# A change to a kernel

A Trainium2 kernel in raw Bass. Each change is traced through the code before it is run; then its result is given, and at the end why.

## The inputs

From the reference program:

~~~python
D_MODEL = 1024
BATCH = 1
SEQ = 512
DEPTH = 2
MEM_LEN = 256
EPS = 1e-6
SSM_HEADS = 16
SSM_HEAD_DIM = 64
D_SSM = SSM_HEADS * SSM_HEAD_DIM
SSM_GROUPS = 4
SSM_STATE = 128
SSM_CONV = 4
SSM_CHUNK = 128
CONV_CH = D_SSM + 2 * SSM_GROUPS * SSM_STATE
MLA_HEADS = 16
QK_NOPE = 64
QK_ROPE = 32
V_DIM = 64
Q_LORA = 384
KV_LORA = 256
D_ATTN = MLA_HEADS * V_DIM
ROPE_THETA = 10000.0
Q_BLOCK = 128
D_MIX = D_SSM + D_ATTN
_O1 = D_SSM
_O2 = _O1 + CONV_CH
_O3 = _O2 + SSM_HEADS
_O4 = _O3 + Q_LORA
_O5 = _O4 + KV_LORA
D_IN = _O5 + QK_ROPE
IN_SPLITS = (_O1, _O2, _O3, _O4, _O5)
MEM_HEADS = 4
MEM_HEAD_DIM = D_MODEL // MEM_HEADS
D_FF = 2816
FFN_CONV = 3
CTX_LEN = 256
GRID_W = 64
N_MIXERS = 3
HEAD_DIM = 64
N_HEADS = D_MODEL // HEAD_DIM
N_KV_HEADS = max(1, N_HEADS // 4)
NA_WIN_H = 8
NA_WIN_W = 16
NA_QCOLS = 16
NA_KCOLS = NA_QCOLS + NA_WIN_W
SWA_RADIUS = 128
D_FF_2 = ((8 * D_MODEL // 3 + 127) // 128) * 128
CONV_W = 3
RMS_EPS = 1e-6
NEG_INF = -1e30
def setup_inputs(seed=0):
    out = dict(first_inputs(seed))
    for name, value in second_inputs(seed + 1).items():
        if name != "x":
            out[name + "_2"] = value
    return out
def setup_inputs(seed=0):
    import zlib
    import numpy as np
    out = dict(_drawn_inputs(seed))
    spreads = {}
    factors = {'ssm_norm': 3.758,
     'q_norm': 4.401,
     'attn_out_norm': 3.351,
     'norm_mem_q': 8.0,
     'norm_mem_kv': 8.0,
     'norm_ffn': 3.464,
     'ffn_conv_b': 3.363,
     'g_attn_2': 8.0,
     'g_ffn_2': 6.501,
     'na_g_q_2': 8.0,
     'na_g_k_2': 8.0,
     'na_rpb_2': 6.698,
     'swa_g_q_2': 8.0,
     'swa_g_k_2': 8.0,
     'swa_sink_2': 8.0,
     'ffn_conv_b_2': 6.983}
    for name, (base, spread) in spreads.items():
        noise = np.random.default_rng([zlib.crc32(name.encode()), seed]).standard_normal(out[name].shape)
        drawn = base * np.exp(spread * noise) if base else spread * noise
        out[name] = jnp.asarray(drawn.astype(out[name].dtype))
    for name, factor in factors.items():
        out[name] = (out[name] * factor).astype(out[name].dtype)
    return out
~~~

## The kernel

This version passes the check below. Parts that the changes do not touch are left out, as marked.

~~~python
from contextlib import ExitStack
import numpy as np
import concourse.bass as bass
from concourse import mybir
F32 = mybir.dt.float32
F32R = mybir.dt.float32r
I32 = mybir.dt.int32
ALU = mybir.AluOpType
ACT = mybir.ActivationFunctionType
AX = mybir.AxisListType
P = 128
SEQ, CTX, DM = 512, 256, 1024
LAYERS = 2
KD = DM // P
QB = SEQ // P
EPS = 1e-6
SSM_HEADS, SSM_DIM, GROUPS, STATE = 16, 64, 4, 128
PER_GROUP = SSM_HEADS // GROUPS
XBC = (SSM_HEADS * SSM_DIM + 2 * GROUPS * STATE) // P
TAPS = 4
NOPE, ROPE, VD = 64, 32, 64
QL, KVL = 384 // P, 256 // P
MLA_HEADS, PAIRS = 16, 8
MEM = 256
MEM_HEADS = 4
FF = 2816 // P
FTAPS = 3
HEADS, HD, KV_HEADS = 16, 64, 4
# ... lines 29 to 71 left out
    at, tile, split, chunk = {}, 0, 0, 0
# ... lines 73 to 80 left out
def columns():
    at, n = {}, 0
    def add(name, k):
        nonlocal n
        at[name] = n
# ... lines 86 to 92 left out
            add((name, l), k)
    for name, k in (("final_norm", KD), ("sink", HEADS), ("cond", 2 * KD), ("eps", 1), ("half_eps", 1), ("hd_eps", 1), ("inv_freq", 1), ("q_sin", 1), ("k_sin", 1)):
        add(name, k)
    return at, n
CONST_NAMES = ["ident", "ones", "blocks", "causal", "anti", "lower", "rot"]
CONST_AT = {k: i * P for i, k in enumerate(CONST_NAMES)}
COS_AT = len(CONST_NAMES) * P
SIN_AT = COS_AT + SEQ
FOLD_AT = SIN_AT + SEQ
SQUARE = 32
SELECT_AT = FOLD_AT + 2 * P - SQUARE
N_CONST = SELECT_AT + SSM_HEADS
MLA_SCALE = (NOPE + ROPE) ** -0.5
def build(nc, a_stream, a_x, a_mem, a_ctx, a_pos, a_cols, a_const, a_bias, a_mod, a_out):
    L, n_tiles = place_linears()
    COL, n_cols = columns()
    with ExitStack() as stack:
# ... lines 110 to 124 left out
        sq = sb("sq", [P, 4, SEQ])
        conv = sb("conv", [P, 4, SEQ])
        rstd = sb("rstd", [P, SEQ])
        lines = sb("lines", [P, 5, SEQ])
        rope_q, rope_kc, rope_ks, var, std = (lines[:, i, :] for i in range(5))
        quarters = sb("quarters", [P, 4, SEQ])
# ... lines 131 to 159 left out
        conv_parts, const_parts = rounded("conv", [P, 4, SEQ]), rounded("const", [P, N_CONST])
        ps = stack.enter_context(nc.psum_tensor("ps", [P, 8, 512], F32))
        psf = ps[:, :, :].rearrange("p b n -> p (b n)")
        def cut(at, *shape, of=arena):
            n = int(np.prod(shape))
            assert at + n <= ARENA
            v = of[:, at:at + n]
            return v if len(shape) == 1 else v.rearrange(
                "p (" + " ".join("abc"[:len(shape)]) + ") -> p " + " ".join("abc"[:len(shape)]),
                **{k: s for k, s in zip("abc", shape)})
        def cut_parts(at, *shape):
            return cut(at, *shape, of=arena_parts)
        def K(name):
            return const[:, CONST_AT[name]:CONST_AT[name] + P]
        def col(key, i=0):
            return cols[:, bass.ds(COL[key] + i, 1)] if not isinstance(i, int) else cols[:, COL[key] + i:COL[key] + i + 1]
        ident, ones = K("ident"), K("ones")
        xbc = cut(0, XBC, SEQ)
        z = cut(8192, KD, SEQ)
        w_high, w_rest = cut_parts(18432, 2, TILE), cut_parts(20480, 2, TILE)
        small, kpe_turned = cut(12288, SMALL, SEQ), cut(12288 + SMALL * SEQ, SEQ)
        qT = cut(15872, 4, SEQ)
        kT = cut(17920, 4, SEQ)
        vT = cut(19968, 2 * QB, V1)
        dt_raw = small[:, QL + KVL, :]
# ... lines 185 to 191 stand in the diff
            return spare[k // 4][0:16, k % 4, :]
        selectors = const_parts[:, SELECT_AT:SELECT_AT + SSM_HEADS]
        cs_parts = hc_parts[:, 6:8, :].rearrange("p a b -> p (a b)")
# ... lines 195 to 201 stand in the diff
        mod_whole = [spare[1][:, v, :] for v in range(2)]
        mod_both, mod_turned = (spare[1][:, 2 * i:2 * i + 2, :].rearrange("p a b -> p (a b)") for i in range(2))
# ... lines 204 to 235 left out
        S = {}
        for name in ("mem_in", "pos_in", "cols_in", "const_in", "tables_in", "ctx_in", "stored", "tile_used", "lin_free",
                     "sq_ready", "sq_added", "norm_mm", "mixed", "squared_gain", "final_done", "turned_sum", "spread", "var_ready", "std_ready", "newton", "rstd_ready", "normed", "modded",
                     "conv_base", "conv_tap", "xbc_ready", "silu_ready", "glu_ready",
# ... lines 240 to 247 stand in the diff
            S[name] = sem(name)
# ... lines 249 to 252 left out
        def wait(eng, name, value):
            if not isinstance(value, int) or value > 0:
                eng.wait_ge(S[name] if isinstance(name, str) else name, value)
# ... lines 256 to 319 left out
        def squares_act(act, nm, src, ready, chunks=None, before={}):
# ... lines 321 to 332 left out
        def squares_pool(pool, nm, chunks=None):
# ... lines 334 to 341 left out
        def norm_pe(pe, nm, only=None):
            wait(pe, "std_ready", nm.i)
            wait(pe, "var_ready", nm.exact0)
            parts = [(std[:, :nm.w], "sq_added", nm.add0 + nm.adds)] if nm.adds else []
            parts += [(sq[:, k % 4, :nm.w], "sq_ready", nm.sq0 + k + 1) for k in range(nm.adds + bool(nm.adds), nm.n)]
            for n, (part, name, value) in enumerate(parts):
                if only and n not in only:
                    continue
                pe.wait_ge(S[name], value)
                if nm.turned is None:
                    mm = pe.matmul(ps[:, nm.bank, :nm.w], ones, part, start=n == 0, stop=n == len(parts) - 1)
                else:
                    c = nm.columns
                    weights = ones[:, 0:1] if c == 1 else pair_of_ones[:, n, :]
                    for t in range(nm.w // P):
                        at = (n * 4 + t) * c
                        mm = pe.matmul(ps[:, nm.bank, at:at + c], part[:, t * P:(t + 1) * P], weights, start=True, stop=True)
                mm.then_inc(S["norm_mm"], 1)
            assert len(parts) == nm.sums
# ... lines 361 to 372 left out
        def root_act(act, nm):
            if nm.turned is None:
                act.wait_ge(S["norm_mm"], nm.mm0 + nm.sums)
            else:
                act.wait_ge(S["turned_sum"], nm.turned0 + 1)
            wait(act, "rstd_ready", nm.i)
            total, root, half_var, _ = nm.stats()
            act.activation(root, total, ACT.Sqrt, bias=col("eps"), scale=1.0 / nm.features).then_inc(S["std_ready"], 1)
            if nm.exact:
                act.activation(half_var, total, ACT.Identity, bias=col("half_eps"), scale=-0.5 / nm.features)\
                   .then_inc(S["var_ready"], 1)
        def turned_sum_dve(dve, nm):
            dve.wait_ge(S["norm_mm"], nm.mm0 + nm.sums)
            n = QB * nm.columns
            dve.tensor_reduce(sum_t[:, 0:n], ps[:, nm.bank, 0:nm.sums * n].rearrange("p (n t) -> p t n", t=n), AX.X, ALU.add).then_inc(S["turned_sum"], 1)
        def inverse_dve(dve, nm, spread=True, summed=False):
            total, t, half_var, r = nm.stats()
            if nm.turned is not None and nm.columns and not summed:
                turned_sum_dve(dve, nm)
            dve.wait_ge(S["std_ready"], nm.i + 1)
            wait(dve, "normed", nm.normed0)
            dve.reciprocal(r, t).then_inc(S["newton" if nm.exact else "rstd_ready"], 1)
            if nm.exact:
                n0 = 3 * nm.exact0
                dve.wait_ge(S["newton"], n0 + 1)
                dve.tensor_tensor(t, r, r, ALU.mult).then_inc(S["newton"], 1)
                dve.wait_ge(S["newton"], n0 + 2)
                dve.wait_ge(S["var_ready"], nm.exact0 + 1)
                dve.tensor_tensor(t, t, half_var, ALU.mult).then_inc(S["newton"], 1)
                dve.wait_ge(S["newton"], n0 + 3)
                dve.scalar_tensor_tensor(out=r, in0=t, scalar=1.5, in1=r, op0=ALU.add, op1=ALU.mult).then_inc(S["rstd_ready"], 1)
            if nm.turned is None:
                dve.wait_ge(S["rstd_ready"], nm.i + 1)
            elif spread:
                dve.wait_ge(S["spread"], nm.turned0 + 1)
# ... lines 408 to 412 left out
            dve.tensor_tensor(mixed_t[:, :], mixed_t[:, :], sum_t[:, 1:2 * QB:2], ALU.mult).then_inc(S["turned_sum"], 1)
        def scale_dve(dve, nm, src, gain_of, dst, chunks=None, ready=lambda k: ()):
# ... lines 415 to 511 left out
        def first_high(act, lin):
            high(act, lin, 0, 0)
            high(act, lin, 0, 1)
# ... lines 515 to 638 left out
        def linear_each(eng, lin, op, half=None, tail=False, head=1, ahead=0):
# ... lines 640 to 716 left out
        def heads_of(a):
            return slice(a * HD, (a + 1) * HD)
        def att_pe(pe, A, p, half, par, first, last, fill={}):
# ... lines 720 to 769 left out
        def att_dve(dve, A, p, half, par, first, last, then={}):
# ... lines 771 to 799 left out
        def att_act(act, A, p, half, par, first, last, then={}):
# ... lines 801 to 861 left out
            return (l * (PAIRS - FIRST_SPLIT) + p - FIRST_SPLIT) * n + section + 1
# ... lines 863 to 869 stand in the diff
# ... lines 870 to 876 left out
            act.activation(mw_high[section], ring[:, t % RING, slice(*SECTIONS[section])], ACT.Copy).then_inc(S["mw_high"], 1)
# ... lines 878 to 931 left out
        def mla_pe(pe, l):
            units = mla_units(l)
            first = U_MLA[l]
            pe.wait_ge(S["normed"], N[l]["kv"].done)
            pe.wait_ge(S["lin_free"], L["z", l].freed)
            for work in mla_project(pe, l, 0, 0):
# ... lines 938 to 944 stand in the diff
# ... lines 945 to 956 left out
            def values(un, un2):
                pe.wait_ge(S["pt_ready"], un2.at + 1)
                if un.b == 0:
                    pe.wait_ge(S["v_evac"], un.pair + 1)
                    wait(pe, "o_evac", 2 * un.pair)
# ... lines 962 to 1020 left out
                dve.tensor_tensor(edge, edge, K("causal"), ALU.add).then_inc(S["biased"], 1)
# ... lines 1022 to 1030 left out
                dve.tensor_copy(h[:, p, :], ps[:, 2, :]).then_inc(S["o_evac"], 2)
# ... lines 1032 to 1148 left out
        def rope_act(act):
# ... lines 1150 to 1152 left out
            act.activation(sine, red, ACT.Sin).then_inc(S["trig"], 1)
# ... lines 1154 to 1160 stand in the diff
                act.wait_ge(S["dt_a"], a0 + 1)
                act.activation(row_of(1), row_of(0), ACT.Abs).then_inc(S["dt_a"], 1)
                act.wait_ge(S["dt_a"], a0 + 2)
                act.activation(row_of(2), row_of(1), ACT.Exp, scale=-1.0).then_inc(S["dt_a"], 1)
                act.activation(decay_a[:, :], cols[r16, COL["a_log", l]:COL["a_log", l] + 1], ACT.Exp).then_inc(S["dt_a"], 1)
            def log():
                act.wait_ge(S["dt_d"], d0 + 1)
                act.activation(row_of(4), row_of(3), ACT.Ln).then_inc(S["dt_a"], 1)
            def ends():
                act.wait_ge(S["dt_d"], d0 + 14)
                for c in range(QB):
                    end = c * P + P - 1
                    act.activation(row_of(1)[:, c * P:(c + 1) * P], row_of(7)[:, c * P:(c + 1) * P], ACT.Exp, scale=-1.0,
# ... lines 1174 to 1180 stand in the diff
            R = row_of
            dve.wait_ge(S["dt_a"], a0 + 3)
# ... lines 1183 to 1186 left out
            dve.wait_ge(S["dt_a"], a0 + 5)
# ... lines 1188 to 1193 left out
            for c in range(QB):
# ... lines 1195 to 1201 stand in the diff
                for c in range(QB):
                    at = (kind * QB + c) * 16
                    mm = pe.transpose(ps[:, 4, at:at + 16], row_of(row)[:, c * P:(c + 1) * P], ident[r16, 0:16])
            mm.then_inc(S["tcol"], 1)
        def tcol(kind, c, h0, hn):
            return tcols[:, kind, :].rearrange("p (c h) -> p c h", h=16)[:, c, h0:h0 + hn]
        CC = slice(0, QB)
        def ssd_pe(pe, l):
            attn = N[l]["attn"]
            pe.wait_ge(S["xbc_ready"], XBC * (l + 1))
            pe.wait_ge(S["rows_split"], 5 * (l + 1))
            pe.wait_ge(S["blocks_ready"], 2)
            def decays(g):
# ... lines 1215 to 1223 stand in the diff
                    pe.wait_ge(S["xd_evac"], l * KD + j - 1)
# ... lines 1225 to 1400 stand in the diff
                if g > 0:
                    pool.wait_ge(S["st_done"], l * GROUPS + g)
                for c in range(QB - 1):
                    ins = pool.tensor_tensor(xd2[:, c, :].rearrange("p (h d) -> p h d", h=4),
# ... lines 1405 to 1424 stand in the diff
                    act.wait_ge(S["xbc_ready"], l * XBC + i * 4 + (j - 3))
                act.activation(conv[:, j, :], ps[:, j, :], ACT.Identity, bias=col(("conv_b", l), m),
                               scale=col(("conv_w", l), m + (TAPS - 1) * XBC)).then_inc(S["conv_base"], 1)
                act.wait_ge(S["lin_free"], L["xbc", l].chunk0 + m + 1)
                act.activation(xbc[:, m, :], conv[:, j, :], ACT.Silu).then_inc(S["xbc_ready"], 1)
# ... lines 1430 to 1435 left out
        at = 0
# ... lines 1437 to 1444 left out
        def taps_dve(dve, lin, base0, taps0, width, taps, then=None, half=None, head=1):
            inner = len(taps) - 1
            def op(i, j, m):
                dve.wait_ge(S["conv_base"], base0 + m + 1)
                for n, (w, shift) in enumerate(taps):
                    if n:
                        dve.wait_ge(S["conv_tap"], taps0 + m * inner + n)
# ... lines 1452 to 1508 left out
        D_AT, at = {}, 0
# ... lines 1510 to 1562 left out
        def down_dve(dve, key, to, width, gate=None, then={}, split=False):
# ... lines 1564 to 1595 left out
        def residual_dve(dve, lin, to, width, gate=None, then=None, half=None):
# ... lines 1597 to 1626 left out
                        dve.tensor_scalar(mod_acc[v], part, cond[:, k, v:v + 1], None, ALU.mult).then_inc(S["mod_step"], 1)
# ... lines 1628 to 1640 left out
            dve.tensor_reduce(to, mod_turned.rearrange("p (b n) -> p b n", n=SQUARE), AX.X, ALU.add).then_inc(S["mod_folded"], 1)
# ... lines 1642 to 1684 left out
        def copy_act(act, lin, to, width, func=ACT.Copy, scale=1.0, then={}, skip=0):
# ... lines 1686 to 1728 left out
        def out_residual_dve(dve, l, to, then={}):
# ... lines 1730 to 1766 left out
        N = []
# ... lines 1768 to 1775 left out
        N2.append(dict(a=Norm(KD, SEQ, DM, bank=6, turned=4, slots=sq), ac=Norm(KD, CTX, DM, bank=6, tail=4), f=Norm(KD, SEQ, DM, turned=4)))
# ... lines 1777 to 1785 left out
        QK_AT, at = {}, 0
# ... lines 1787 to 1862 left out
            def cut(self, tiles, n):
                un = self.units[n]
                return tiles[n % len(tiles)][:, 0:un.step * len(un.heads)].rearrange("p (a k) -> p a k", a=len(un.heads))[:, :, 0:un.w]
# ... lines 1866 to 1972 left out
        NA = Duo(U_NA, INV_NA, na_blocks(), na_prob, na_probT, "na_evac", [("lin_free", L["v", 0].chunk0 + 1)],
# ... lines 1974 to 2048 left out
        def rope2_dve(dve, m):
            dve.wait_ge(S["rot_mm"], m + 1)
            wait(dve, "roped", m - 3)
            dve.tensor_tensor(conv[:, m % 4, :], ps[:, 6 + m % 2, :], const[:, SIN_AT:SIN_AT + SEQ], ALU.mult).then_inc(S["rot_sin"], 1)
            dve.wait_ge(S["rot_sin"], m + 1)
            dve.wait_ge(S["rot_cos"], m + 1)
            dve.tensor_tensor(rope2_chunk(m), rope2_chunk(m), conv[:, m % 4, :], ALU.add).then_inc(S["roped"], 1)
# ... lines 2056 to 2070 left out
        def swa_blocks():
            out = []
            for p in range(PAIRS):
                kv = p // 2
                for b in range(QB):
                    lo_b, hi_b = max(b - 1, 0), min(b + 2, QB)
                    win = (hi_b - lo_b) * P
                    add = []
                    if b > 0:
                        add.append((0, P, K("anti")))
                    if b < QB - 1:
                        add.append(((b + 1 - lo_b) * P, (b + 2 - lo_b) * P, K("causal")))
                    k = [(0, win + CTX, lo_b * P)] if hi_b == QB else [(0, win, lo_b * P), (win, win + CTX, SEQ)]
                    def values(kb, a, kv=kv, lo_b=lo_b, win=win):
# ... lines 2085 to 2088 left out
        SWA = Duo(U_SWA, INV_SWA, swa_blocks(), swa_prob, swa_probT, "swa_evac",
# ... lines 2090 to 2093 left out
        def swa_dve(dve):
            added = [0]
            def top(n):
# ... lines 2097 to 2099 left out
                for lo, hi, mask in un.of.add:
                    part = SWA.scores(n)[:, :, lo:hi]
                    dve.tensor_tensor(part, part, mask.unsqueeze(1).to_broadcast([P, len(un.heads), P]), ALU.add).then_inc(S["biased"], 1)
# ... lines 2103 to 2122 left out
            N, per = len(SWA.units), len(SWA.units) // PAIRS
# ... lines 2124 to 2314 left out
        def _(dve):
            for l in range(LAYERS):
# ... lines 2317 to 2324 left out
                if l == 0:
                    dve.wait_ge(S["tables_in"], 16)
                    dve.tensor_copy(blocks_r, K("blocks")).then_inc(S["blocks_ready"], 1)
                    dve.tensor_copy(selectors, const[:, SELECT_AT:SELECT_AT + SSM_HEADS]).then_inc(S["blocks_ready"], 1)
                    rope_dve(dve)
                taps_dve(dve, L["xbc", l], CB_FIRST[l], TAPS_AT["xbc", l], SEQ, conv_taps(l))
                norm_dve(dve, n["q"], of(small), lambda k: col(("q_norm", l), k), of(small))
                norm_dve(dve, n["kv"], lambda k: small[:, QL + k, :], lambda k: col(("kv_norm", l), k), lambda k: small[:, QL + k, :])
# ... lines 2333 to 2345 left out
                if l == 0:
                    dve.wait_ge(S["cond_ready"], 1)
# ... lines 2348 to 2410 left out
        def _(act):
# ... lines 2412 to 2418 left out
            for l in range(LAYERS):
# ... lines 2420 to 2445 left out
                copy_act(act, L["z", l], lambda m: z[:, m, :], SEQ, ACT.Silu,
                         then={0: latent_q, 1: latent_kv, 2: lambda: root_act(act, n["kv"]), 3: exponent, 4: log, 6: ends})
# ... lines 2448 to 2454 stand in the diff
                def residuals(*chunks):
# ... lines 2456 to 2640 left out
    def put(key, tiles):
        assert len(tiles) == plan[key].tiles, key
        out[plan[key].tile0:plan[key].done] = tiles
    half, rot = ROPE // 2, np.r_[ROPE // 2:ROPE, 0:ROPE // 2]
# ... lines 2645 to 2653 left out
        put(("xbc", l), tiles_of(w[:, o[0]:o[1]]))
# ... lines 2655 to 2694 left out
def pack_columns(a):
    at, n = columns()
    out = np.zeros((P, n), np.float32)
    def put(key, v):
        v = np.asarray(v, np.float32).reshape(-1, P).T
        out[:, at[key]:at[key] + v.shape[1]] = v
    rows = np.arange(P)
    for l in range(LAYERS):
# ... lines 2703 to 2716 left out
        put(("gq", l), np.tile((a["na_g_q_2"] if l == 0 else a["swa_g_q_2"])[0], 2))
        put(("gk", l), np.tile((a["na_g_k_2"] if l == 0 else a["swa_g_k_2"])[0], 2))
# ... lines 2719 to 2729 left out
def pack_constants():
    out = np.zeros((P, N_CONST), np.float32)
    i, j = np.arange(P)[:, None], np.arange(P)[None, :]
    def put(name, v):
        out[:, CONST_AT[name]:CONST_AT[name] + P] = v
    put("ident", i == j)
    put("ones", 1.0)
    put("blocks", i // HD == j // HD)
    put("causal", np.where(j <= i, 0.0, NEG))
    put("anti", np.where(j >= i, 0.0, NEG))
    put("lower", i <= j)
    half = HD // 2
    put("rot", np.where((i // HD == j // HD) & (j % HD < half) & (i % HD == j % HD + half), -1.0, 0.0)
        + np.where((i // HD == j // HD) & (j % HD >= half) & (i % HD == j % HD - half), 1.0, 0.0))
    t = np.arange(SEQ)
# ... lines 2745 to 2755 left out
def pack_bias(rpb):
    t = np.arange(SEQ)
    row, col = by_columns(t)
# ... lines 2759 to 2792 left out
~~~

## The check

Each version is built for the chip and then run in the instruction-level simulator with its race detector on. The run must end, and the outputs must be finite and agree with the reference within bounds. A version can fail by a data race, a semaphore race, a deadlock, NaN or inf, wrong values, a read of memory that it has not written, or a refusal by the build. The simulator fills memory that was never written with NaN and refuses most reads of bytes that still belong to an earlier tile.

## Change 1, to the kernel above

~~~diff
--- before.py
+++ after.py
@@ -185,7 +185,7 @@
         xd = cut(12288, QB, 1024)
         prevs = [cut(16384, 3, 256), cut(5120, 3, 256)]
         xd2 = cut(17152, 3, 256)
-        ytmp = cut(4096, 2, SEQ)
+        diag = cut(17920, 4, P)
         tcols = cut(22528, 3, 4 * 16)
         spare = [t[:, :, :].rearrange("p a b -> p (a b)").rearrange("p (g n) -> p g n", n=SEQ) for t in (ctx, hc)]
         def row_of(k):
@@ -195,7 +195,9 @@
         cs_high, cs_rest = cut_parts(12288 + SMALL * SEQ, SEQ)[0:16, :], cut(12288 + (SMALL - 1) * SEQ, SEQ)[0:16, :]
         cbm = spare[0]
         btok = hc[:, 0:6, :].rearrange("p a b -> p (a b)").rearrange("p (g c n) -> p g c n", g=GROUPS, c=3)
-        ecs, mdec = sq, conv
+        ecs = sq
+        decayed = [[conv[:, r, :].rearrange("p (c n) -> p c n", c=QB) for r in range(4)],
+                   [std.rearrange("p (c n) -> p c n", c=QB), var.rearrange("p (c n) -> p c n", c=QB), sq[:, :, 0:P], quarters[:, :, 0:P]]]
         cs_h = [prob[:, 0, 0:512], prob[:, 1, 0:512], probT[:, 0, 0:512], probT[:, 1, 0:512]]
         mod_tile = [spare[0][:, 0:2, :], spare[0][:, 2:4, :], sq[:, 0:2, :], sq[:, 2:4, :]]
         mod_acc = [ps[:, 5 + v, :] for v in range(2)]
@@ -240,8 +242,8 @@
                      "h_half", "h_ready", "raw_half", "raw_used", "tile_half", "half_ready", "rest_ready", "gh_ready", "g_ready", "ang", "trig", "rope_done", "kpe_mul", "kpe_ready", "q_proj", "q_evac", "k_evac", "v_evac", "o_evac",
                      "mla_inv", "mla_pn", "sc_done", "biased", "max_raw", "nm_ready", "p_done", "ri_ready", "pn_done", "pt_done",
                      "pt_ready", "pv_done", "dt_a", "dt_d", "tcol", "xs_t", "xd_evac", "xd2_ready", "b_t", "b_evac", "cb_done",
-                     "cb_evac", "csb_done", "rows_split", "attn_rows", "ecs_ready", "t_ready", "e_ready", "m_ready", "st_done", "prev_step",
-                     "cs_ready", "y_done", "y_evac", "yz_ready", "cond_ready", "mod_step", "mod_turned", "mod_folded", "mod_summed",
+                     "cb_evac", "csb_done", "rows_split", "attn_rows", "ecs_ready", "e_ready", "prev_first", "diag_ready", "m_ready", "st_done", "prev_step",
+                     "cs_ready", "y_done", "yz_ready", "cond_ready", "mod_step", "mod_turned", "mod_folded", "mod_summed",
                      "mod_ready", "gain_ready", "qsq_ready", "qsq_split", "qsq_mm", "blocks_ready", "qstd_ready", "qrstd_ready", "rot_mm",
                      "rot_cos", "rot_sin", "roped", "shifted", "inv_spread", "inv_row", "sink_exp", "sum_ready", "mo_evac", "na_evac", "swa_evac", "o_high", "o_rest", "mo_high",
                      "k_proj", "lat_high", "lat_rest", "mw_high", "mw_rest", "k_turned", "pre_high", "pre_rest", "pre_rows", "pre_scaled", "nsink_ready"):
@@ -863,7 +865,7 @@
         def lat_high_act(act, l, k):
             if k == 0:
                 act.wait_ge(S["normed"], N[l]["kv"].done)
-                act.wait_ge(S["dt_d"], 15 * (l + 1))
+                act.wait_ge(S["dt_d"], 16 * (l + 1))
             act.activation(lat_high[k], small[:, k, :], ACT.Copy).then_inc(S["lat_high"], 1)
         def mw_high_act(act, l, p, section):
             t = L["mla", l].tile0 + 2 * p
@@ -938,7 +940,7 @@
                 work()
             pe.wait_ge(S["kpe_ready"], 4 * (l + 1))
             pe.wait_ge(S["tables_in"], 16)
-            pe.wait_ge(S["dt_d"], 15 * (l + 1))
+            pe.wait_ge(S["dt_d"], 16 * (l + 1))
             def scores(un):
                 wait(pe, "p_done", un.at - 2 if un.u >= 3 else first)
                 if un.b == 0:
@@ -1154,7 +1156,7 @@
             act.activation(rope_kc[lo, :], ang, ACT.Sin).then_inc(S["trig"], 1)
         r16 = slice(0, 16)
         def dt_act(act, l):
-            a0, d0 = 9 * l, 15 * l
+            a0, d0 = 9 * l, 16 * l
             def exponent():
                 act.activation(row_of(0), dt_raw[r16, :], ACT.Identity, bias=cols[r16, COL["dt_bias", l]:COL["dt_bias", l] + 1])\
                    .then_inc(S["dt_a"], 1)
@@ -1174,7 +1176,7 @@
                                    bias=row_of(7)[:, end:end + 1]).then_inc(S["dt_a"], 1)
             return exponent, log, ends
         def dt_dve(dve, l):
-            a0, d0 = 9 * l, 15 * l
+            a0, d0 = 9 * l, 16 * l
             def after(k, ins_of):
                 wait(dve, "dt_d", d0 + k)
                 ins_of().then_inc(S["dt_d"], 1)
@@ -1195,7 +1197,8 @@
                 cc = slice(c * P, (c + 1) * P)
                 after(10, lambda: dve.tensor_tensor_scan(row_of(7)[:, cc], ones[r16, :], row_of(2)[:, cc], 0.0, ALU.mult, ALU.add))
             dve.wait_ge(S["tcol"], l + 1)
-            dve.tensor_copy(tcols[:, :, :], ps[:, 4, 0:192].rearrange("p (k n) -> p k n", k=3)).then_inc(S["dt_d"], 1)
+            dve.tensor_scalar(tcols[:, 1, :], ps[:, 4, 64:128], -1.0, None, ALU.mult).then_inc(S["dt_d"], 1)
+            dve.tensor_copy(tcols[:, 0:3:2, :], ps[:, 4, 0:192].rearrange("p (k n) -> p k n", k=3)[:, 0:3:2, :]).then_inc(S["dt_d"], 1)
         def dt_pe(pe, l):
             pe.wait_ge(S["dt_a"], 9 * (l + 1))
             for kind, row in enumerate((0, 7, 1)):
@@ -1215,9 +1218,7 @@
                 for r in range(PER_GROUP):
                     hd = g * PER_GROUP + r
                     if g > 0:
-                        at = l * SSM_HEADS + hd - PER_GROUP + 1
-                        pe.wait_ge(S["ecs_ready"], at)
-                        pe.wait_ge(S["t_ready"], at)
+                        pe.wait_ge(S["m_ready"], l * SSM_HEADS + hd - PER_GROUP + 1)
                     pe.matmul(ps[:, r, :], selectors[:, hd:hd + 1].to_broadcast([P, P]), cs_parts, start=True, stop=True).then_inc(S["csb_done"], 1)
             def tokens(j):
                 if j >= 2:
@@ -1225,176 +1226,209 @@
                 for c in range(QB):
                     mm = pe.transpose(ps[:, 6 + j % 2, c * P:(c + 1) * P], xbc[:, j, c * P:(c + 1) * P], ident)
                 mm.then_inc(S["xs_t"], 1)
-            def inputs(g):
+            def products(g):
                 if g >= 2:
                     pe.wait_ge(S["b_evac"], l * GROUPS + g - 1)
-                for c in range(QB - 1):
-                    mm = pe.transpose(ps[:, 4 + g % 2, c * P:(c + 1) * P], xbc[:, KD + g, c * P:(c + 1) * P], ident)
-                mm.then_inc(S["b_t"], 1)
-            def products(g):
-                pe.wait_ge(S["b_evac"], l * GROUPS + 3 + g % 2)
-                if g >= 2:
-                    pe.wait_ge(S["cb_evac"], l * GROUPS + g - 1)
                 for c in range(QB):
                     cc = slice(c * P, (c + 1) * P)
                     mm = pe.matmul(ps[:, 4 + g % 2, cc], xbc[:, KD + g, cc], xbc[:, KD + GROUPS + g, cc], start=True, stop=True)
                 mm.then_inc(S["cb_done"], 1)
+            def inputs(g):
+                pe.wait_ge(S["cb_evac"], l * GROUPS + g + 1)
+                for c in range(QB - 1):
+                    mm = pe.transpose(ps[:, 4 + g % 2, c * P:(c + 1) * P], xbc[:, KD + g, c * P:(c + 1) * P], ident)
+                mm.then_inc(S["b_t"], 1)
             def states(g):
                 if g == 0:
-                    pe.wait_ge(S["cb_evac"], GROUPS * (l + 1))
+                    pe.wait_ge(S["b_evac"], GROUPS * (l + 1))
                 else:
-                    pe.wait_ge(S["prev_step"], 3 * (l * GROUPS + g))
+                    pe.wait_ge(S["prev_first"], l * GROUPS + g)
+                    pe.wait_ge(S["prev_step"], 2 * (l * GROUPS + g))
                 pe.wait_ge(S["xd2_ready"], l * GROUPS + g + 1)
                 for c in range(QB - 1):
                     mm = pe.matmul(ps[:, 4 + c // 2, c % 2 * 256:c % 2 * 256 + 256], btok[:, g, c, :], xd2[:, c, :], start=True, stop=True)
                 mm.then_inc(S["st_done"], 1)
+            def skip(j):
+                pe.wait_ge(S["diag_ready"], l * KD + j + 1)
+                if j >= 2:
+                    pe.wait_ge(S["yz_ready"], l * KD + j - 1)
+                elif j == 1:
+                    pe.wait_ge(S["attn_rows"], l + 1)
+                else:
+                    pe.wait_ge(S["turned_sum"], attn.turned0 + 1)
+                pe.matmul(ps[:, 6 + j % 2, :], diag[:, j % 4, :], xbc[:, j, :], start=True, stop=False)
             def outputs(g, q):
                 heads = [(half, 2 * q + half, g * PER_GROUP + 2 * q + half) for half in range(2)]
                 pe.wait_ge(S["m_ready"], l * SSM_HEADS + heads[1][2] + 1)
                 pe.wait_ge(S["cs_ready"], l * SSM_HEADS + heads[1][2] + 1)
-                pe.wait_ge(S["prev_step"], 3 * (l * GROUPS + g + 1))
-                if g > 0:
-                    pe.wait_ge(S["y_evac"], l * KD + 2 * (g - 1) + q + 1)
-                elif q:
-                    pe.wait_ge(S["attn_rows"], l + 1)
-                else:
-                    pe.wait_ge(S["turned_sum"], attn.turned0 + 1)
+                pe.wait_ge(S["prev_first"], l * GROUPS + g + 1)
+                pe.wait_ge(S["prev_step"], 2 * (l * GROUPS + g + 1))
                 for c in range(QB):
                     cc = slice(c * P, (c + 1) * P)
                     for half, r, hd in heads:
-                        mm = pe.matmul(ps[heads_of(half), 6 + q, cc], xd[:, c, hd * 64:hd * 64 + 64], mdec[:, r, cc], start=True, stop=c == 0)
+                        mm = pe.matmul(ps[heads_of(half), 6 + q, cc], xd[:, c, hd * 64:hd * 64 + 64], decayed[g % 2][r][:, c, :], start=False, stop=False)
                     for half, r, hd in heads if c else ():
-                        mm = pe.matmul(ps[heads_of(half), 6 + q, cc], prevs[g % 2][:, c - 1, r * 64:r * 64 + 64], cs_h[r][:, cc], start=False, stop=True)
+                        mm = pe.matmul(ps[heads_of(half), 6 + q, cc], prevs[g % 2][:, c - 1, r * 64:r * 64 + 64], cs_h[r][:, cc], start=False, stop=c == QB - 1)
                 mm.then_inc(S["y_done"], 1)
             pe.wait_ge(S["o_evac"], MLA_HEADS * (l + 1))
+            tokens(0)
+            tokens(1)
             decays(0)
+            products(0)
+            products(1)
+            tokens(2)
+            tokens(3)
             inputs(0)
+            tokens(4)
             inputs(1)
-            for j in range(4):
-                tokens(j)
+            tokens(5)
+            products(2)
+            tokens(6)
+            products(3)
+            tokens(7)
+            pe.wait_ge(S["xd_evac"], l * KD + KD - 1)
+            norm_pe(pe, attn)
             inputs(2)
             inputs(3)
-            for j in range(4, KD):
-                tokens(j)
-            for g in range(2):
-                products(g)
-            pe.wait_ge(S["xd_evac"], KD * (l + 1))
-            norm_pe(pe, attn)
-            for g in range(2, GROUPS):
-                products(g)
             states(0)
+            skip(0)
             for g in range(GROUPS):
                 outputs(g, 0)
                 if g == 0:
+                    pe.wait_ge(S["xd_evac"], KD * (l + 1))
                     spread_pe(pe, attn)
                 if g + 1 < GROUPS:
+                    decays(g + 1)
+                    if g > 0:
+                        skip(2 * g + 1)
                     states(g + 1)
-                    decays(g + 1)
+                if g == 0:
+                    skip(1)
+                if g + 1 < GROUPS:
+                    skip(2 * g + 2)
+                else:
+                    skip(KD - 1)
                 outputs(g, 1)
         def ssd_act(act, l):
-            def highs_of(g):
-                for k in (2 * g, 2 * g + 1):
-                    act.wait_ge(S["y_evac"], l * KD + k + 1)
+            def high_of(*chunks):
+                for k in chunks:
+                    act.wait_ge(S["yz_ready"], l * KD + k + 1)
                     o_high_act(act, O_OUT[l] + k, "normed", N[l]["attn"].normed0 + k + 1, o_high[:, k, :], h[:, k, :])
-            def inputs(*groups):
-                for g in groups:
-                    act.wait_ge(S["b_t"], l * GROUPS + g + 1)
-                    act.activation(btok[:, g, :, :], ps[:, 4 + g % 2, 0:384].rearrange("p (c n) -> p c n", c=3), ACT.Copy)\
-                       .then_inc(S["b_evac"], 1)
-            for g in range(GROUPS):
+            def grown(g, *heads):
                 at = l * SSM_HEADS + g * PER_GROUP
-                if g > 0:
-                    act.wait_ge(S["prev_step"], 3 * (l * GROUPS + g))
-                for r in range(PER_GROUP):
+                for r in heads:
                     act.wait_ge(S["csb_done"], at + r + 1)
                     if g > 0:
                         act.wait_ge(S["cs_ready"], at - PER_GROUP + r + 1)
+                        act.wait_ge(S["prev_step"], 2 * (l * GROUPS + g))
                     act.activation(ecs[:, r, P:], ps[:, r, P:], ACT.Exp).then_inc(S["ecs_ready"], 1)
-                if g == 0:
-                    inputs(0, 1)
-                for r in range(PER_GROUP):
-                    if g > 0:
-                        act.wait_ge(S["y_done"], l * KD + 2 * (g - 1) + r // 2 + 1)
+            def shrunk(g, *heads):
+                for r in heads:
+                    act.wait_ge(S["ecs_ready"], l * SSM_HEADS + g * PER_GROUP + r + 1)
                     for c in range(QB):
                         cc = slice(c * P, (c + 1) * P)
-                        ins = act.activation(mdec[:, r, cc], ps[:, r, cc], ACT.Relu, bias=tcol(1, c, g * PER_GROUP + r, 1), scale=-1.0)
-                    ins.then_inc(S["t_ready"], 1)
-                    act.wait_ge(S["t_ready"], at + r + 1)
-                    act.activation(mdec[:, r, :], mdec[:, r, :], ACT.Exp, scale=-1.0).then_inc(S["e_ready"], 1)
-                    if g == 0 and r == 1:
-                        inputs(2, 3)
-                if g == 0:
-                    root_act(act, N[l]["attn"])
-                else:
-                    highs_of(g - 1)
-            first_high(act, L["out", l])
-            highs_of(GROUPS - 1)
+                        ins = act.activation(ps[:, r, cc], ps[:, r, cc], ACT.Exp, bias=tcol(1, c, g * PER_GROUP + r, 1))
+                    ins.then_inc(S["e_ready"], 1)
+            def first_state(g):
+                act.wait_ge(S["st_done"], l * GROUPS + g + 1)
+                act.activation(prevs[g % 2][:, 0, :], ps[:, 4, 0:256], ACT.Copy).then_inc(S["prev_first"], 1)
+            def inputs(g):
+                act.wait_ge(S["b_t"], l * GROUPS + g + 1)
+                act.activation(btok[:, g, :, :], ps[:, 4 + g % 2, 0:384].rearrange("p (c n) -> p c n", c=3), ACT.Copy)\
+                   .then_inc(S["b_evac"], 1)
+            grown(0, 0, 1, 2, 3)
+            shrunk(0, 0)
+            inputs(0)
+            shrunk(0, 1)
+            inputs(1)
+            shrunk(0, 2, 3)
+            inputs(2)
+            inputs(3)
+            first_state(0)
+            root_act(act, N[l]["attn"])
+            for g in range(1, GROUPS):
+                grown(g, 0, 1, 2, 3)
+                shrunk(g, 0)
+                first_state(g)
+                shrunk(g, 1, 2, 3)
+                if g == 2:
+                    first_high(act, L["out", l])
+                high_of(*range(2 * g - 2, 2 * g))
+            high_of(KD - 2, KD - 1)
         def ssd_dve(dve, l):
             attn = N[l]["attn"]
             def rests_of(*chunks):
                 for k in chunks:
                     o_rest_dve(dve, O_OUT[l] + k, o_high[:, k, :], h_parts[:, k, :], h[:, k, :])
+            def tokens(*chunks):
+                for j in chunks:
+                    dve.wait_ge(S["xs_t"], l * KD + j + 1)
+                    dve.tensor_tensor(xd[:, :, j * P:(j + 1) * P].rearrange("p c (h d) -> p c h d", h=2),
+                                      ps[:, 6 + j % 2, :].rearrange("p (c h d) -> p c h d", c=QB, h=2),
+                                      tcol(0, CC, 2 * j, 2).unsqueeze(3).to_broadcast([P, QB, 2, 64]), ALU.mult).then_inc(S["xd_evac"], 1)
+            def products(*groups):
+                for g in groups:
+                    dve.wait_ge(S["cb_done"], l * GROUPS + g + 1)
+                    dve.tensor_tensor(cbm[:, g, :].rearrange("p (c n) -> p c n", c=QB), ps[:, 4 + g % 2, :].rearrange("p (c n) -> p c n", c=QB),
+                                      K("lower").unsqueeze(1).to_broadcast([P, QB, P]), ALU.mult).then_inc(S["cb_evac"], 1)
             def masked(g, *heads):
                 for r in heads:
                     dve.wait_ge(S["e_ready"], l * SSM_HEADS + g * PER_GROUP + r + 1)
-                    dve.tensor_tensor(mdec[:, r, :], mdec[:, r, :], cbm[:, g, :], ALU.mult).then_inc(S["m_ready"], 1)
+                    if g >= 2:
+                        dve.wait_ge(S["y_done"], l * KD + 2 * (g - 2) + r // 2 + 1)
+                    dve.wait_ge(S["cb_evac"], l * GROUPS + g + 1)
+                    dve.scalar_tensor_tensor(out=decayed[g % 2][r], in0=ps[:, r, :].rearrange("p (c n) -> p c n", c=QB), scalar=1.0,
+                                             in1=cbm[:, g, :].rearrange("p (c n) -> p c n", c=QB), op0=ALU.min, op1=ALU.mult).then_inc(S["m_ready"], 1)
             def running(g):
-                at, to = 3 * (l * GROUPS + g), prevs[g % 2]
-                dve.wait_ge(S["st_done"], l * GROUPS + g + 1)
+                at, to = 2 * (l * GROUPS + g), prevs[g % 2]
+                dve.wait_ge(S["prev_first"], l * GROUPS + g + 1)
                 dve.wait_ge(S["ecs_ready"], l * SSM_HEADS + (g + 1) * PER_GROUP)
-                dve.tensor_copy(to[:, 0, :], ps[:, 4, 0:256]).then_inc(S["prev_step"], 1)
                 for c in (1, 2):
-                    dve.wait_ge(S["prev_step"], at + c)
+                    wait(dve, "prev_step", at + c - 1)
                     end = c * P + P - 1
                     for r in range(PER_GROUP):
                         of_head = slice(r * 64, r * 64 + 64)
                         ins = dve.scalar_tensor_tensor(out=to[:, c, of_head], in0=to[:, c - 1, of_head], scalar=ecs[:, r, end:end + 1],
                                                        in1=ps[:, 4 + c // 2, c % 2 * 256 + r * 64:c % 2 * 256 + r * 64 + 64], op0=ALU.mult, op1=ALU.add)
                     ins.then_inc(S["prev_step"], 1)
-            def output(j):
+            def gated(j):
                 dve.wait_ge(S["y_done"], l * KD + j + 1)
-                wait(dve, "yz_ready", l * KD + j - 1)
-                dve.scalar_tensor_tensor(out=ytmp[:, j % 2, :], in0=xbc[:, j, :], scalar=col(("dskip", l), j), in1=ps[:, 6 + j % 2, :],
-                                         op0=ALU.mult, op1=ALU.add).then_inc(S["y_evac"], 1)
-            def gated(j):
-                dve.wait_ge(S["y_evac"], l * KD + j + 1)
-                dve.wait_ge(S["yz_ready"], l * KD + j)
-                dve.tensor_tensor(z[:, j, :], z[:, j, :], ytmp[:, j % 2, :], ALU.mult).then_inc(S["yz_ready"], 1)
+                dve.tensor_tensor(z[:, j, :], z[:, j, :], ps[:, 6 + j % 2, :], ALU.mult).then_inc(S["yz_ready"], 1)
             def scaled(*chunks):
                 for k in chunks:
                     dve.scalar_tensor_tensor(out=h[:, k, :], in0=h[:, k, :], scalar=col(("attn_norm", l), k), in1=rstd[:, :], op0=ALU.mult,
                                              op1=ALU.mult).then_inc(S["normed"], 1)
-            dve.wait_ge(S["dt_d"], 15 * (l + 1))
-            for j in range(KD):
-                dve.wait_ge(S["xs_t"], l * KD + j + 1)
-                dve.tensor_tensor(xd[:, :, j * P:(j + 1) * P].rearrange("p c (h d) -> p c h d", h=2),
-                                  ps[:, 6 + j % 2, :].rearrange("p (c h d) -> p c h d", c=QB, h=2),
-                                  tcol(0, CC, 2 * j, 2).unsqueeze(3).to_broadcast([P, QB, 2, 64]), ALU.mult).then_inc(S["xd_evac"], 1)
-            for g in range(GROUPS):
-                if g == 2:
-                    turned_sum_dve(dve, attn)
-                dve.wait_ge(S["cb_done"], l * GROUPS + g + 1)
-                dve.tensor_tensor(cbm[:, g, :].rearrange("p (c n) -> p c n", c=QB), ps[:, 4 + g % 2, :].rearrange("p (c n) -> p c n", c=QB),
-                                  K("lower").unsqueeze(1).to_broadcast([P, QB, P]), ALU.mult).then_inc(S["cb_evac"], 1)
-            masked(0, 0, 1)
+            dve.wait_ge(S["dt_d"], 16 * (l + 1))
+            tokens(0, 1)
+            products(0, 1)
+            tokens(2, 3, 4)
+            masked(0, 0)
+            tokens(5)
+            products(2)
+            tokens(6)
+            masked(0, 1)
+            products(3)
+            tokens(7)
+            turned_sum_dve(dve, attn)
+            masked(0, 2, 3)
             running(0)
-            masked(0, 2, 3)
-            inverse_dve(dve, attn, summed=True)
+            inverse_dve(dve, attn, spread=False, summed=True)
+            gated(0)
+            dve.wait_ge(S["spread"], attn.turned0 + 1)
             dve.tensor_copy(rstd[:, :], attn.rows()).then_inc(S["attn_rows"], 1)
             dve.wait_ge(S["attn_rows"], l + 1)
             for g in range(GROUPS):
                 if g > 0:
-                    masked(g, 0, 1, 2, 3)
+                    gated(2 * g)
+                    rests_of(2 * g - 2, 2 * g - 1)
                 scaled(2 * g, 2 * g + 1)
-                output(2 * g)
                 if g + 1 < GROUPS:
                     running(g + 1)
-                if g > 0:
-                    rests_of(2 * g - 2, 2 * g - 1)
-                output(2 * g + 1)
-            gated(KD - 2)
+                    masked(g + 1, 0, 1)
+                gated(2 * g + 1)
+                if g + 1 < GROUPS:
+                    masked(g + 1, 2, 3)
             rests_of(KD - 2, KD - 1)
-            gated(KD - 1)
         def ssd_pool(pool, l):
             def inner(g):
                 pool.wait_ge(S["xd_evac"], l * KD + 2 * g + 2)
@@ -1405,20 +1439,31 @@
                                              xd[:, c, g * 256:(g + 1) * 256].rearrange("p (h d) -> p h d", h=4),
                                              tcol(2, c, 4 * g, 4).unsqueeze(2).to_broadcast([P, 4, 64]), ALU.mult)
                 ins.then_inc(S["xd2_ready"], 1)
-            inner(0)
-            for g in range(GROUPS):
-                at = l * SSM_HEADS + g * PER_GROUP
-                for r in range(PER_GROUP):
+            def decayed_rows(g, *heads):
+                for r in heads:
                     if g > 0:
                         pool.wait_ge(S["y_done"], l * KD + 2 * (g - 1) + r // 2 + 1)
-                    pool.wait_ge(S["ecs_ready"], at + r + 1)
+                    pool.wait_ge(S["ecs_ready"], l * SSM_HEADS + g * PER_GROUP + r + 1)
                     pool.tensor_tensor(cs_h[r][:, P:], xbc[:, KD + GROUPS + g, P:], ecs[:, r, P:], ALU.mult).then_inc(S["cs_ready"], 1)
+            def skip_weights(*chunks):
+                for j in chunks:
+                    if j >= 4:
+                        pool.wait_ge(S["y_done"], l * KD + j - 3)
+                    pool.tensor_scalar(diag[:, j % 4, :], ident, col(("dskip", l), j), None, ALU.mult).then_inc(S["diag_ready"], 1)
+            pool.wait_ge(S["o_evac"], MLA_HEADS * (l + 1))
+            skip_weights(0, 1)
+            inner(0)
+            decayed_rows(0, 0, 1, 2, 3)
+            skip_weights(2, 3)
+            inner(1)
+            for g in range(1, GROUPS):
+                decayed_rows(g, 0, 1)
+                skip_weights(2 * g + 2)
                 if g + 1 < GROUPS:
                     inner(g + 1)
-                if g > 0:
-                    for j in (2 * g - 2, 2 * g - 1):
-                        pool.wait_ge(S["y_evac"], l * KD + j + 1)
-                        pool.tensor_tensor(z[:, j, :], z[:, j, :], ytmp[:, j % 2, :], ALU.mult).then_inc(S["yz_ready"], 1)
+                decayed_rows(g, 2, 3)
+                if 2 * g + 3 < KD:
+                    skip_weights(2 * g + 3)
         def xbc_act(act, l):
             def op(i, j, m):
                 if not (isinstance(i, int) and i == 0):
@@ -2448,7 +2493,7 @@
                 mla_act(act, l)
                 ssd_act(act, l)
                 squares_act(act, n["ssm"], of(z), lambda k: [("yz_ready", l * KD + k + 1), ("cs_ready", (l + 1) * SSM_HEADS),
-                                                             ("prev_step", 3 * (l + 1) * GROUPS)])
+                                                             ("y_done", (l + 1) * KD)])
                 act.dma_start(m_in[:, :, :], a_mem).then_inc(S["mem_in"], 16)
                 def memory(*chunks):
                     return lambda: squares_act(act, n["mkv"], of(m_in), lambda k: [("mem_in", 16 * (l + 1))], chunks)
~~~

### Trace

1. Diff, in order.
- Arena: `ytmp` (4096..5120) goes, `diag` (17920..18432) comes. `mdec` becomes `decayed[0]` = conv and `decayed[1]` = std, var, `sq[:, :, 0:P]`, `quarters[:, :, 0:P]`.
- Semaphores: `t_ready` and `y_evac` go, `prev_first` and `diag_ready` come. `prev_step` is 2 per group, `dt_d` 16 per layer.
- `tcols[:, 1]` is negated. PE is reordered, and `skip(j)` opens the bank 6/7 groups.
- ACT exponentiates in place in banks 0..3 and copies the first state. DVE clamps, masks and gates.
- Pool builds `diag` and no longer touches z. The ssm squares wait on `y_done`.

2. `dt_d`: the last copy was increment 15. Now `tensor_scalar` is 15 and the stepped `tensor_copy` over kinds 0 and 2 is 16, so waits of 16*(l+1) and d0 = 16*l agree. Each DVE operand has one PSUM input. `tcol(1)` holds -cs, read only as the Exp bias. Consistent.

3. Space: xd 12288..16384, prevs[0] 16384..17152, xd2 17152..17920, diag 17920..18432, w_high from 18432. Nothing overlaps. kT of the attention also covers 17920; Pool first executes `pool.wait_ge(S["o_evac"], MLA_HEADS * (l + 1))`, after the PE reads. Closed.

4. Banks 4/5. products(0), (1) open them; inputs(g) waits `cb_evac` g+1; products(2) waits `b_evac` 1 and products(3) waits 2; inputs(2), (3) wait `cb_evac` 3 and 4; states(0) waits `b_evac` 4. For states(g), ACT reads bank 4 and increments `prev_first`. DVE waits that before reading bank 4 (c=1) and bank 5 (c=2), and states(g+1) waits both `prev_first` g+1 and `prev_step` 2(g+1). No two engines meet in a bank.

5. Banks 0..3. decays(g) waits `m_ready` of the same head one group earlier. That follows `e_ready`, which follows `ecs_ready` through the wait in `shrunk`. PE, ACT read, ACT in-place write and DVE read are chained. The in-place output is fp32, legal for ScalarE in PSUM.

6. Banks 6/7. skip(0) waits `turned_sum`; skip(1) waits `attn_rows`, after the rstd copy of the spread rows; skip(2) waits `yz_ready` 1, skip(7) waits 6, each being the gating of chunk j-2. Does the accumulation hold? `skip` starts over 128 partitions and 512 columns, so every has_written bit is set. The 64-row matmuls with start=False then add, as the Trainium skill's PSUM page states. The column groups never restart the bank. diag = ident*dskip gives D*x, the removed term.

7. Who may still read `decayed[1]`? std and var belong to norms. masked(1, 0) comes after `turned_sum`, which waits `norm_mm`, and after the spread. sq is split: ecs uses columns P and up, the new view uses 0:P. quarters is written at masked(1, 3), after DVE waited `spread`; its users are left out. Group 3 waits `y_done` 2*(3-2)+r//2+1 = 3 or 4, the outputs of group 1. The ssm squares now wait `y_done` 8, behind which stand `prev_step` 8 and the PE reads of std, var and sq.

8. prevs: ACT writes prevs[0] for g=2 after `st_done` 3. states(2) stands behind outputs(0, 1) and outputs(1, 0) on PE, and the TensorE page states that matmuls complete in program order. prevs[1] at 5120..5888 lies on B chunks 10 and 11, whose last reads precede states(0). Running steps: for c=1 the wait is `at`, for c=2 `at+1`. Fine.

9. Pool diag counts. Weights 0, 1, 2, 3 come first; g=1 gives 4 and 5, g=2 gives 6 and 7, and g=3 calls `skip_weights(2 * g + 2)` = 8 with no guard. So is there a ninth increment per layer? Yes: layer 0 ends with `diag_ready` = 9, while layer 1 skip(0) waits 8+0+1 = 9. Every layer 1 wait is one short. Column dskip+8 lies inside `cols`, since later keys follow.

10. Does the short wait let PE read stale diag in layer 1? Pool order: w0, w1, inner(0), four rows, w2, w3, inner(1), rows(1; 0, 1), w4, inner(2), rows(1; 2, 3), w5, rows(2; 0, 1), w6, inner(3), rows(2; 2, 3), w7, rows(3; 0, 1), w8, rows(3; 2, 3).
- skip(0) and skip(1) follow states(0), which waited `xd2_ready` of inner(0), behind w0 and w1.
- skip(2) and skip(3) follow states(1), behind inner(1) and so w2, w3.
- skip(4) follows states(2), behind inner(2) and w4.
- skip(5) follows outputs(2, 0), whose `cs_ready` is behind w5.
- skip(6) follows states(3), behind inner(3) and w6.
- skip(7) follows outputs(3, 0), whose `cs_ready` is behind w7.
Each Q7 core takes its Pool instructions in order (the Trainium skill's TensorE page: per-Q7 strict FIFO), and a later completion needs all cores. Every write is therefore covered.

11. w8 overwriting slot 0: it waits `y_done` 5, past skip(4), the last reader in the layer, and it precedes rows(3; 2, 3), hence `y_done` 8. Later owners of those bytes wait behind that. The slip is harmless; all increments are Pool's, in order.

12. Deadlock. Start: DVE masked(0, 0) needs ACT grown(0) and decays(0), both free; PE products(2) needs ACT inputs(0), after shrunk(0, 0). Middle: DVE running(2) needs first_state(2), which on ACT follows high_of(0, 1), needing `yz_ready` 2 and `normed` 2, both earlier on DVE. rests_of(0, 1) needs ACT g=1, already reachable. running(3) needs high_of(2, 3): `yz_ready` 4 and `normed` 4, done in DVE g=1. End: gated(6), rests(4, 5), scaled, gated(7), then high_of(6, 7). gated(0) stands before the spread wait, and outputs(0, 0) stands before spread_pe. No cycle.

13. Values. The old code formed exp(-relu(cs_s - cs_t)). The new one forms exp(cs_t - cs_s), then min with 1, times cbm. Above the diagonal the exponent is positive and may pass 88 over 128 steps; the a_log and dt_bias draws are left out. An inf there becomes 1 under min and then times 0 gives 0, with no NaN. Only a checker that rejects an intermediate inf would object.

14. `first_high` moved to g=2 on ACT: w_high at 18432 is not live in the scan, and its own waits are left out.

15. Weighing: no certain fault. The riskiest new access is PE reading `diag` in layer 1 under a wait one short, closed by the `xd2_ready` and `cs_ready` waits. The leftover risk is an intermediate inf in PSUM, then the unseen users of quarters. A pass is forecast.

Verdict before the run: it passes the check (chance of passing: 77 in 100).

### Result

The version produced NaN or inf.

~~~text
NonfiniteError: dt.float32@ps_set+1024:[[4096, 128], [1, 128]]_acted has 93 nonfinite elements, 0.567626953125%
~~~

## Trying a fix

Step 13 names the fault. The message's `ps_set+1024`, read in elements like its step 4096, is bank 2, columns 0 to 127; 93 of 16384 is its 0.567626953125%. A repair must bound `shrunk`'s exponent at zero before Exp, since DVE's min comes after the write.

~~~diff
--- before.py
+++ after.py
@@ -243,5 +243,5 @@
                      "mla_inv", "mla_pn", "sc_done", "biased", "max_raw", "nm_ready", "p_done", "ri_ready", "pn_done", "pt_done",
                      "pt_ready", "pv_done", "dt_a", "dt_d", "tcol", "xs_t", "xd_evac", "xd2_ready", "b_t", "b_evac", "cb_done",
-                     "cb_evac", "csb_done", "rows_split", "attn_rows", "ecs_ready", "e_ready", "prev_first", "diag_ready", "m_ready", "st_done", "prev_step",
+                     "cb_evac", "csb_done", "rows_split", "attn_rows", "ecs_ready", "t_ready", "e_ready", "prev_first", "diag_ready", "m_ready", "st_done", "prev_step",
                      "cs_ready", "y_done", "yz_ready", "cond_ready", "mod_step", "mod_turned", "mod_folded", "mod_summed",
                      "mod_ready", "gain_ready", "qsq_ready", "qsq_split", "qsq_mm", "blocks_ready", "qstd_ready", "qrstd_ready", "rot_mm",
@@ -1198,5 +1198,5 @@
                 after(10, lambda: dve.tensor_tensor_scan(row_of(7)[:, cc], ones[r16, :], row_of(2)[:, cc], 0.0, ALU.mult, ALU.add))
             dve.wait_ge(S["tcol"], l + 1)
-            dve.tensor_scalar(tcols[:, 1, :], ps[:, 4, 64:128], -1.0, None, ALU.mult).then_inc(S["dt_d"], 1)
+            dve.tensor_copy(tcols[:, 1, :], ps[:, 4, 64:128]).then_inc(S["dt_d"], 1)
             dve.tensor_copy(tcols[:, 0:3:2, :], ps[:, 4, 0:192].rearrange("p (k n) -> p k n", k=3)[:, 0:3:2, :]).then_inc(S["dt_d"], 1)
         def dt_pe(pe, l):
@@ -1328,6 +1328,8 @@
                     for c in range(QB):
                         cc = slice(c * P, (c + 1) * P)
-                        ins = act.activation(ps[:, r, cc], ps[:, r, cc], ACT.Exp, bias=tcol(1, c, g * PER_GROUP + r, 1))
-                    ins.then_inc(S["e_ready"], 1)
+                        ins = act.activation(ps[:, r, cc], ps[:, r, cc], ACT.Relu, bias=tcol(1, c, g * PER_GROUP + r, 1), scale=-1.0)
+                    ins.then_inc(S["t_ready"], 1)
+                    act.wait_ge(S["t_ready"], l * SSM_HEADS + g * PER_GROUP + r + 1)
+                    act.activation(ps[:, r, :], ps[:, r, :], ACT.Exp, scale=-1.0).then_inc(S["e_ready"], 1)
             def first_state(g):
                 act.wait_ge(S["st_done"], l * GROUPS + g + 1)
~~~

Relu of cs_s - cs_t is never negative, so Exp with scale -1.0 stays within 0 and 1. `tcols[:, 1, :]` returns to +cs, and `dt_d` still counts 16. `t_ready` orders the in-place Relu before Exp, one increment per head; `e_ready` keeps its count. It adds one semaphore. Faults later in the scan, such as users of `quarters` in left-out lines or the accumulation in banks 6 and 7, could still show. Chance of passing: 77 in 100.

The patched version passed the check.

The run confirms that bounding the exponent before the Exp removes the inf, and that no second failure stood behind it in this check; the patched version was not run on a chip. The patch cures the fault. The bound need not be zero, as the text before the patch has it: any bound above zero at which Exp stays finite would leave the rest to the min and the mask (not run). The patch gives up the single ACT pass per head: Relu and Exp now both run, with a `t_ready` wait between them. The negated `tcols[:, 1, :]` goes too, and `op0=ALU.min` no longer changes any value.

## Why change 1 failed

The rule is the check's own: a version fails by "NaN or inf", and the message shows that the simulator applies this to the output of an intermediate activation in PSUM as well. Before the change, `ACT.Relu` with scale=-1.0 and bias +cs ran ahead of `ACT.Exp, scale=-1.0`, so no result exceeded 1. The new `op0=ALU.min` comes one instruction too late.

On a chip the inf would likely do no harm: min with 1 gives 1, `lower` multiplies it by 0, and the next `start=True` matmul overwrites the bank (not run).

The trace in hindsight. Step 13 went wrong in its weighing. It derived the overflow and then wrote "Only a checker that rejects an intermediate inf would object", although the check's text says that a version fails by "NaN or inf", without exempting intermediate results. Step 15 ranked that as leftover risk under a pass.

Step 13 assumed that a later `min` counts as protection, and left the size of the exponent aside because the draws are left out. The printed removal of `ACT.Relu, bias=tcol(1, c, g * PER_GROUP + r, 1), scale=-1.0` showed that the change dropped the bound in front of the Exp. A sum over up to 127 steps for 16 heads, with no printed limit, called for "NaN or inf" as the first forecast.

Step 9's ninth `diag_ready` increment per layer recounts correctly. The patched version keeps that line and passed, which agrees with steps 10 and 11 that it is harmless.

To carry over. When a change moves a clamp or mask from before an Exp to after it, bound the Exp's argument over the masked entries as well. Under a check that rejects inf on the way, a later min or multiplication by zero does not help.
